# A change to a kernel

A Trainium2 kernel in raw Bass for eight cores. Each change is traced through the code before it is run; then its result is given, and at the end why.

## The inputs

From the reference program:

~~~python
D_MODEL = 1024
BATCH = 16
SEQ = 2048
DEPTH = 2
N_META = 16
BLOCK = 128
PAD_FRONT = BLOCK - N_META
ATT_HEADS = 8
ATT_KV_HEADS = 2
ATT_HEAD_DIM = 64
ATT_WIDTH = ATT_HEADS * ATT_HEAD_DIM
ATT_KV_WIDTH = ATT_KV_HEADS * ATT_HEAD_DIM
WINDOW = 128
N_BUCKETS = 32
MAX_EXACT = N_BUCKETS // 2
MAX_DISTANCE = 128
RET_HEADS = 4
RET_HEAD_DIM = 128
RET_WIDTH = RET_HEADS * RET_HEAD_DIM
ROT_BASE = 10000.0
CONV_WIDTH = 512
CONV_K = 3
N_BRANCH = 3
BRANCH_WIDTH = 512
SPLITS = (ATT_WIDTH, ATT_KV_WIDTH, ATT_KV_WIDTH, ATT_WIDTH,
          RET_WIDTH, RET_WIDTH, RET_WIDTH, RET_WIDTH,
          CONV_WIDTH, CONV_WIDTH, CONV_WIDTH, CONV_WIDTH,
          N_BRANCH * D_MODEL)
PROJ_WIDTH = 8448
RMS_EPS = 1e-6
GN_EPS = 1e-6
NEG_INF = -1e30
kernel_name = "hybrid_gated_swa_retention_shortconv"
def setup_inputs(seed: int = 0) -> dict:
    key = jax.random.key(seed)
    ks = jax.random.split(key, 10)
    f32 = jnp.float32
    x = jax.random.normal(ks[0], (BATCH, SEQ, D_MODEL), f32)
    meta_tokens = jax.random.normal(ks[1], (N_META, D_MODEL), f32)
    rel_bias = 0.1 * jax.random.normal(ks[2], (N_BUCKETS, ATT_HEADS), f32)
    norm_pre = 1.0 + 0.01 * jax.random.normal(ks[3], (DEPTH, D_MODEL), f32)
    w_in = jax.random.normal(ks[4], (DEPTH, D_MODEL, PROJ_WIDTH), f32) * (D_MODEL ** -0.5)
    conv_w = jax.random.normal(ks[5], (DEPTH, CONV_K, CONV_WIDTH), f32) * (CONV_K ** -0.5)
    attn_sinks = 0.5 * jax.random.normal(ks[6], (DEPTH, ATT_HEADS), f32)
    w_branch = jax.random.normal(ks[7], (DEPTH, N_BRANCH, BRANCH_WIDTH, D_MODEL), f32) * (BRANCH_WIDTH ** -0.5)
    w_out = jax.random.normal(ks[8], (DEPTH, D_MODEL, D_MODEL), f32) * (D_MODEL ** -0.5)
    norm_post = 1.0 + 0.01 * jax.random.normal(ks[9], (DEPTH, D_MODEL), f32)
    return {"x": x, "meta_tokens": meta_tokens, "rel_bias": rel_bias, "norm_pre": norm_pre,
            "w_in": w_in, "conv_w": conv_w, "attn_sinks": attn_sinks, "w_branch": w_branch,
            "w_out": w_out, "norm_post": norm_post}
~~~

## The kernel

This version passes the check below. Parts that the changes do not touch are left out, as marked.

~~~python
import math
from contextlib import ExitStack
import numpy as np
import concourse.bass as bass
import concourse.mybir as mybir
from concourse.bass_utils import run_bass_kernel_spmd
F32 = mybir.dt.float32
BF16 = mybir.dt.bfloat16
I32 = mybir.dt.int32
ALU = mybir.AluOpType
AF = mybir.ActivationFunctionType
AX = mybir.AxisListType
D = 1024
PW = 8448
NM = 16
NEG = -1.0e30
# ... lines 17 to 23 left out
class Buf:
    __slots__ = ("name", "writers", "readers")
    def __init__(self, name=""):
        self.name = name
        self.writers = {}
        self.readers = {}
# ... lines 30 to 34 left out
class Op:
    __slots__ = ("eng", "fn", "waits", "signal", "dma", "order", "sigval", "end")
# ... lines 37 to 44 left out
class Rec:
# ... lines 46 to 49 left out
    def transpose(self, *a, **k):
        self.calls.append(lambda e: e.transpose(*a, **k))
# ... lines 52 to 55 left out
    def tensor_copy(self, *a, **k):
        self.calls.append(lambda e: e.tensor_copy(*a, **k))
    def tensor_tensor(self, *a, **k):
        self.calls.append(lambda e: e.tensor_tensor(*a, **k))
    def tensor_scalar(self, *a, **k):
        self.calls.append(lambda e: e.tensor_scalar(*a, **k))
# ... lines 62 to 71 left out
    def memset(self, *a, **k):
        self.calls.append(lambda e: e.memset(*a, **k))
    def reciprocal(self, *a, **k):
        self.calls.append(lambda e: e.reciprocal(*a, **k))
    def dma_start(self, *a, **k):
        self.calls.append(lambda e: e.dma_start(*a, **k))
    def wait_ge(self, *a, **k):
        self.calls.append(lambda e: e.wait_ge(*a, **k))
# ... lines 80 to 83 left out
class Sched:
# ... lines 85 to 95 left out
    def add(self, eng, fn, reads=(), writes=(), dma=None, end=0.0):
        rec = Rec()
        fn(rec)
        op = Op()
        op.eng = eng
        op.fn = rec.play
        op.waits = []
        op.signal = False
        op.dma = dma
        op.sigval = None
        op.end = end
        if dma is not None:
            dma.count += 16
            op.order = dma.count
        else:
            self.ncomp[eng] += 1
            op.order = self.ncomp[eng]
        seen = self.seen[eng]
        best = {}
        for d in self.deps(reads, writes):
            if d.dma is None and d.eng == "pe" and eng == "pe" and dma is None:
                continue
            if d.dma is not None and d.dma.group and d.dma is dma:
                continue
            key = id(d.dma) if d.dma is not None else d.eng
            order = (1 << 60) if (d.dma is not None and d.dma.group) else d.order
            if seen.get(key, -1) >= order:
                continue
            seen[key] = order
            best[key] = d
        for d in best.values():
            op.waits.append(d)
            d.signal = True
        mykey = id(dma) if dma is not None else eng
        for b in writes:
            if b.readers:
                b.writers = {mykey: op}
                b.readers = {}
            else:
                b.writers[mykey] = op
        for b in reads:
            b.readers[mykey] = op
        self.q[eng].append(op)
        return op
    def emit(self, block, sems):
# ... lines 141 to 148 left out
        for eng in ENGS:
            ops = self.q[eng]
            def body(e, ops=ops, eng=eng):
                for op in ops:
                    for d in op.waits:
                        if d.dma is not None:
                            e.wait_ge(d.dma.sem, d.dma.count if d.dma.group else d.order)
# ... lines 156 to 158 left out
                    if op.dma is not None:
                        ins.then_inc(op.dma.sem, 16)
# ... lines 161 to 163 left out
class Tok:
    __slots__ = ("n", "wait")
    def __init__(self, n=1):
        self.n = n
        self.wait = []
class Pool:
    def __init__(self, items, name):
        self.free = list(items)
        self.name = name
        self.wait = []
        for it in self.free:
            it.pool = self
class Alloc:
    __slots__ = ("pool",)
    def __init__(self, pool):
        self.pool = pool
class Req:
    __slots__ = ("alts", "reads", "writes", "pools", "dma", "slack", "nbytes")
    def __init__(self, alts, reads=(), writes=(), pools=(), dma=None, slack=None, nbytes=0):
        self.alts = alts
        self.reads = list(reads)
        self.writes = list(writes)
        self.pools = pools
        self.dma = dma
        self.slack = slack
        self.nbytes = nbytes
# ... lines 190 to 201 left out
class Weaver:
    def __init__(self, S):
        self.S = S
# ... lines 205 to 211 left out
    def spawn(self, gen, prio, name=""):
        self.n += 1
        f = Flow(gen, prio, self.n, name)
        self.open[self.n] = name
        self.step(f, None)
    def hit(self, tok):
        tok.n -= 1
        if tok.n == 0:
            w, tok.wait = tok.wait, []
            for f in w:
                self.step(f, None)
    def put(self, *items):
        for it in items:
            p = it.pool
            if p.wait:
                f = p.wait.pop(0)
                self.step(f, it)
            else:
                p.free.append(it)
    def step(self, f, val):
        while True:
# ... lines 233 to 238 left out
            if isinstance(r, Tok):
                if r.n <= 0:
                    continue
                r.wait.append(f)
                return
            if isinstance(r, Alloc):
# ... lines 245 to 248 left out
                r.pool.wait.append(f)
# ... lines 250 to 262 left out
        return sorted(pool.free, key=self.avail)[k]
    def est(self, r):
# ... lines 265 to 269 left out
        for p, k in need.items():
            if len(p.free) < k:
                return None
            tp = max(tp, sorted(self.avail(i) for i in p.free)[k - 1] + LAT)
        ds = list(self.S.deps(r.reads, r.writes))
        for a in r.alts:
# ... lines 276 to 280 left out
            for d in ds:
                x = d.end + (lat if (d.eng != eng or d.dma is not None) else (0.0 if eng == "pe" else 0.06))
# ... lines 283 to 287 left out
    def run(self):
        while self.live:
# ... lines 290 to 299 left out
            _, f, (t0, a) = pick
# ... lines 301 to 304 left out
            for p in r.pools:
                it = self.pick(p)
                p.free.remove(it)
                got.append(it)
            eng, fn, dur = a
            if r.dma is not None:
# ... lines 311 to 313 left out
                self.bus = start + r.nbytes / rate
# ... lines 315 to 320 left out
                    self.gaps[f.name] = self.gaps.get(f.name, 0.0) + t0 - self.t["pe"]
                self.t[eng] = end
                self.busy[eng] += dur
            w = r.writes + [it.b for it in got]
            self.S.add(eng, (lambda e, fn=fn, got=got: fn(e, *got)) if got else fn, r.reads, w, r.dma, end)
            self.step(f, got)
# ... lines 327 to 341 stand in the diff
    nf = np.maximum(n, 1).astype(np.float32)
    large = 16 + (np.log(nf / np.float32(16)) / np.float32(math.log(128 / 16)) * np.float32(16)).astype(np.int32)
    large = np.minimum(large, 31)
    return np.where(n < 16, n, large)
def bucket_runs():
    bk = t5_bucket_np(np.arange(128))
    runs = []
    d = 16
    while d < 128:
        e = d
        while e + 1 < 128 and bk[e + 1] == bk[d]:
            e += 1
        runs.append((int(bk[d]), d, e))
        d = e + 1
    return runs
def host_consts(npos):
    half = 64
    lin = np.linspace(0.0, 1.0, half, dtype=np.float32)
    theta = (np.float32(1.0) / np.power(np.float32(10000.0), lin)).astype(np.float32)
    pos = np.arange(npos).astype(np.float32)
    ang = (pos[None, :] * theta[:, None]).astype(np.float32)
    cos = np.cos(ang).astype(np.float32)
    sin = np.sin(ang).astype(np.float32)
    rot = np.stack([np.concatenate([cos, cos], 0), np.concatenate([sin, -sin], 0)], axis=1)
    lg = np.array(LG)
    i = np.arange(128, dtype=np.float64)
    cf = np.zeros((128, 528), np.float32)
    jj = np.arange(128)[:, None]
    ii = np.arange(128)[None, :]
    for h in range(4):
        cf[:, h * 128:(h + 1) * 128] = (ii >= jj) / G128[h]
        cf[:, 512 + h] = np.exp(-i * lg[h]) * (128.0 ** -0.5)
        cf[:, 516 + h] = GN_EPS * np.exp(-2.0 * i * lg[h]) / (G128[h] ** 2)
    ident = np.eye(128, dtype=np.float32)
    return np.ascontiguousarray(rot, dtype=np.float32), cf, ident
W_TILES = [
# ... lines 378 to 382 left out
for _d in range(8):
    W_TILES.append(("m%d" % _d, [(5376 + g * 1024 + _d * 128, 5376 + g * 1024 + (_d + 1) * 128) for g in G_ORDER]))
def tile_plan():
    plan = {}
    off = 0
    for nm, rs in W_TILES:
        n = sum(b - a for a, b in rs)
        plan[nm] = (8, n, off)
        off += 8 * 128 * n
    for q in range(4):
        plan["b%d" % q] = (12, 256, off)
        off += 12 * 128 * 256
    for h in range(2):
        plan["o%d" % h] = (8, 512, off)
        off += 8 * 128 * 512
    return plan, off
def pack_weights(w_in, w_branch, w_out):
    depth = w_in.shape[0]
    plan, total = tile_plan()
    out = np.empty((depth, total), np.float32)
    for l in range(depth):
        for nm, rs in W_TILES:
            kc, n, off = plan[nm]
            t = np.concatenate([w_in[l][:, a:b] for a, b in rs], axis=1)
            out[l, off:off + 1024 * n] = t.reshape(8, 128, n).transpose(1, 0, 2).ravel()
        for q in range(4):
            kc, n, off = plan["b%d" % q]
            t = w_branch[l][:, :, q * 256:(q + 1) * 256].reshape(12, 128, n)
            out[l, off:off + 12 * 128 * n] = t.transpose(1, 0, 2).ravel()
        for h in range(2):
            kc, n, off = plan["o%d" % h]
# ... lines 414 to 419 stand in the diff
    nc = bass.Bass("TRN2", target_bir_lowering=False)
    S = Sched()
    W = Weaver(S)
    SL = nblk * 128
    nck = nblk // NB
    CW = NB * 128
    plan, total = tile_plan()
    def din(name, shape):
        return nc.dram_tensor(name, list(shape), F32, kind="ExternalInput").ap()
    x_d = din("x", [nseq, SL, D])
    meta_d = din("meta_tokens", [NM, D])
# ... lines 431 to 437 stand in the diff
    cf_d = din("c_f32", [128, 528])
    id_d = din("c_ident", [128, 128])
    out_d = nc.dram_tensor("out", [nseq, SL, D], F32, kind="ExternalOutput").ap()
    wb_h = nc.dram_tensor("w_bf16", [depth, total], BF16)
    xs_d = nc.dram_tensor("xs", [max(depth - 1, 1), nseq, SL, D], F32).ap()
    xm_d = nc.dram_tensor("xm", [max(depth - 1, 1), NM, D], F32).ap()
    G_h = nc.dram_tensor("Gscr", [8, 128, 384], F32)
    es = ExitStack()
    with es:
        cnt = [0]
        def sb(shape, dt, name):
            cnt[0] += 1
            nm = "%s_%d" % (name, cnt[0])
            return TB(es.enter_context(nc.sbuf_tensor(nm, list(shape), dt)), Buf(nm))
        def sem(name):
            cnt[0] += 1
            return es.enter_context(nc.semaphore("%s_%d" % (name, cnt[0])))
        def dsem(name, group=False):
            return DmaSem(sem(name), group)
        def pool(n, shape, dt, name, nsem=0):
            items = [sb(shape, dt, name) for _ in range(n)]
            for it in items:
                it.sems = [dsem("d_" + name) for _ in range(nsem)]
# ... lines 461 to 463 left out
        for k in range(8):
            ps_items.append(TB(es.enter_context(nc.psum_tensor("ps%d" % k, [128, 512], F32)), Buf("ps%d" % k)))
        PS = Pool(ps_items, "psum")
        cf = sb([128, 528], F32, "cf")
        ident = sb([128, 128], BF16, "ident")
        maskT = cf.t[:, 0:512]
        gk_tok = cf.t[:, 512:516]
        epsT = cf.t[:, 516:520]
        bias = sb([128, 8, 256], BF16, "bias")
        sink = sb([128, depth * 8], F32, "sink")
        nsink = sb([128, depth * 8], F32, "nsink")
        wcv = sb([128, depth, 3, 4], F32, "wcv")
        gpre = sb([128, D], F32, "gpre")
        gpost = sb([128, D], F32, "gpost")
        gsem = [dsem("d_g") for _ in range(2)]
        rot = sb([128, 2, CW], F32, "rot")
        rot_sem = dsem("d_rot")
        rotm = sb([128, 2, NM], F32, "rotm")
# ... lines 482 to 484 left out
        hTm_p = pool(1, [128, 8, NM], BF16, "hTm")
        c4 = pool(8, [128, 4, CW], BF16, "c4")
        c4m = pool(9, [128, 4, NM], BF16, "c4m")
        Vm = sb([NM, 1, 512], BF16, "Vm")
        kT = sb([128, 2, 128 + CW], BF16, "kT")
        kTm = sb([128, 2, NM], BF16, "kTm")
        Vx = sb([128, NB + 1, 2, 65], BF16, "Vx")
        Vxm = sb([NM, 1, 2, 65], BF16, "Vxm")
        u = sb([128, 4, 2 + CW], BF16, "u")
        um = sb([128, 4, 2 + NM], BF16, "um")
        p_p = pool(2, [128, 4, 256], BF16, "p")
# ... lines 496 to 503 left out
        tm_p = pool(8, [128, CW], BF16, "tm")
        y_p = pool(3, [128, 512], BF16, "y")
        is_p = pool(2, [128, 512], BF16, "isT")
        kt_p = pool(2, [128, 512], BF16, "ktok")
        cc_p = pool(2, [128, CW], BF16, "cc")
        f_p = pool(12, [128, 512], F32, "f")
# ... lines 510 to 556 stand in the diff
            m.l, m.s, m.k, m.meta, m.W, m.nb, m.T = l, None, -1, True, NM, 1, NM
            m.full = l < depth - 1
            cs = []
            for s in range(nseq):
                for k in range(nck):
                    c = Chunk()
                    c.l, c.s, c.k, c.meta, c.W, c.nb, c.T = l, s, k, False, CW, NB, 128
                    c.full = True
                    cs.append(c)
            layers.append((m, cs))
        groups = []
        chunks = []
        for m, cs in layers:
            groups.append([m, cs[0]])
            groups.extend([c] for c in cs[1:])
            chunks.extend([m] + cs)
        for i, c in enumerate(chunks):
            c.i = i
            c.hT_ok = Tok(c.nb)
            c.q_ok = Tok(4)
            c.kv_ok = Tok(5 if not c.meta else 4)
            c.ag_ok = Tok(4)
            c.rk_ok = Tok(4)
            c.rq_ok = Tok(4)
            c.rv_ok = Tok(c.nb)
            c.rg_ok = Tok(4)
            c.br_ok = [Tok(c.nb), Tok(c.nb), Tok(4)]
            c.S_done = Tok(2 * c.nb)
            c.att_n = 2 * c.nb
            c.PV_done = Tok(2 * c.nb)
            c.u_done = Tok(4)
            c.ret_n = 2 * c.nb - 1 if c.meta else 2 * c.nb
            c.Yb = [None] * (c.nb + 1)
            c.Yb_ok = [Tok() for _ in range(c.nb + 1)]
            c.Y_done = Tok()
            c.tm = {}
            c.tm_ok = {(d, g): Tok() for d in range(8) for g in range(3)}
            c.mx_ok = Tok(8)
            c.x_ok = [Tok() for _ in range(c.nb)]
            c.stored = [Buf("xs_%d_%d" % (i, b)) for b in range(c.nb)]
            c.rot_ok = Tok()
            c.rot_n = 8
            c.rot_done = Tok(8)
# ... lines 600 to 602 left out
        gp_ok = [Tok() for _ in range(depth)]
        gp_free = [Tok(sum(c.nb for c in chunks if c.full and c.l == l)) for l in range(depth)]
# ... lines 605 to 613 left out
        def dve(fn, n, reads, writes=(), pools=(), dur=None):
            return Req([("dve", fn, t_dps(n) if dur is None else dur)], reads, writes, pools)
        def act(fn, n, reads, writes=(), pools=(), ptr=0):
            return Req([("act", fn, t_act(n, ptr))], reads, writes, pools)
        def either(fa, fd, n, reads, writes=(), pools=(), nd=None):
            return Req([("act", fa, t_act(n)), ("dve", fd, t_dps(n if nd is None else nd))], reads, writes, pools)
        def copy_alts(out, in_, n, reads, writes, pools=()):
            return either(lambda e: e.copy(out=out, in_=in_), lambda e: e.tensor_copy(out=out, in_=in_), n, reads, writes, pools)
        def rsqrt(dst, src, tmp, rw):
            n = dst.shape[1]
            a, b, c = (tmp.t[0:dst.shape[0], k * n:(k + 1) * n] for k in range(3))
            ai = tmp.t.bitcast(I32)[0:dst.shape[0], 0:n]
# ... lines 626 to 628 left out
                      n, bufs, [tmp.b], dur=q)
            yield dve(lambda e: e.tensor_scalar(out=dst.bitcast(I32), in0=ai, scalar1=-1.0, scalar2=1597463007.0,
                                                op0=ALU.mult, op1=ALU.add), n, bufs, bufs, dur=q)
            for _ in range(2):
                yield dve(lambda e: e.tensor_tensor(out=a, in0=dst, in1=dst, op=ALU.mult), n, bufs, bufs, dur=q)
                yield dve(lambda e: e.tensor_tensor(out=b, in0=a, in1=src, op=ALU.mult), n, bufs, bufs, dur=q)
                yield dve(lambda e: e.tensor_scalar(out=c, in0=b, scalar1=-0.5, scalar2=1.5, op0=ALU.mult, op1=ALU.add),
# ... lines 636 to 649 stand in the diff
                    dst = slot.t[:, 0:sz]
                    if first:
                        src = bass.AP(wp_h, l * total + off, [[sz, 128], [1, sz]])
                        yield Req([("pool", lambda e: e.dma_start(out=dst, in_=src), 0.0)], [], [slot.b], dma=slot.sems[0],
                                  nbytes=sz * 256)
                        bb = wb_b.setdefault((l, nm), Buf("wb"))
                        bsrc = bass.AP(wb_h, l * total + off, [[sz, 128], [1, sz]])
                        box = w_tok(gi, nm)
                        box[1] = slot
                        yield Req([("sp", lambda e: e.dma_start(out=bsrc, in_=dst), 0.0)], [slot.b], [bb], dma=slot.sems[2],
                                  nbytes=sz * 256)
                        W.hit(box[0])
                    else:
                        bsrc = bass.AP(wb_h, l * total + off, [[sz, 128], [1, sz]])
                        yield Req([("sp", lambda e: e.dma_start(out=dst, in_=bsrc), 0.0)], [wb_b[(l, nm)]], [slot.b],
                                  dma=slot.sems[1], nbytes=sz * 256)
# ... lines 666 to 671 stand in the diff
            kc, n, off = plan[nm]
            slot = box[1]
            return slot, slot.t[:, 0:kc * n].rearrange("p (a b) -> p a b", a=kc)
        def load_x(c, b, it, s_):
            r = c.T
            if c.l == 0:
                src = meta_d if c.meta else x_d[c.s, (c.k * NB + b) * 128:(c.k * NB + b + 1) * 128, :]
# ... lines 679 to 683 left out
            return Req([("sp", lambda e: e.dma_start(out=it.t[0:r, :], in_=src), 0.0)], rd, [it.b], dma=s_, nbytes=r * 4096)
        def norm_flow():
            lay = -1
            for c in chunks:
                if c.l != lay:
                    lay = c.l
                    yield Req([("sp", lambda e, l=lay: e.dma_start(out=gpre.t[:], in_=npre_d[l:l + 1, :].broadcast_to([128, D])), 0.0)],
                              [], [gpre.b], dma=gsem[0], nbytes=1 << 19)
                    yield dve(lambda e: e.tensor_scalar(out=gpre.t[:], in0=gpre.t[:], scalar1=32.0, scalar2=None, op0=ALU.mult),
                              1024, [gpre.b], [gpre.b])
                c.hT = yield Alloc(hTm_p if c.meta else hT_p)
                r = c.T
                for b0 in range(0, c.nb, 2):
# ... lines 697 to 699 left out
                    for b in bs:
                        if c.l > 0:
                            yield by_key[(c.l - 1, c.s, c.k)].x_ok[b]
                        it = yield Alloc(x_p)
                        yield load_x(c, b, it, it.sems[0])
                        xs.append(it)
                    st = yield Alloc(sm_p)
                    tmp = yield Alloc(sm_p)
                    hs = []
                    for j in range(nbb):
                        hh = yield Alloc(h_p)
                        hs.append(hh)
# ... lines 712 to 714 left out
                    yield dve(lambda e: e.tensor_scalar(out=st.t[0:r, 2:2 + nbb], in0=st.t[0:r, 0:nbb], scalar1=1024.0 * RMS_EPS,
                                                        scalar2=None, op0=ALU.add), 2, [st.b], [st.b], dur=0.16)
                    yield from rsqrt(st.t[0:r, 4:4 + nbb], st.t[0:r, 2:2 + nbb], tmp, [st.b])
                    for j in range(nbb):
                        hh = hs[j]
                        yield dve(lambda e, j=j, hh=hh: e.scalar_tensor_tensor(
                            out=hh.t[0:r, :], in0=xs[j].t[0:r, :], scalar=st.t[0:r, 4 + j:5 + j], in1=gpre.t[0:r, :],
                            op0=ALU.mult, op1=ALU.mult), 1100, [xs[j].b, st.b, gpre.b], [hh.b])
                        W.put(xs[j])
                        W.spawn(norm_out(c, bs[j], hh), 2, "norm_out")
# ... lines 725 to 888 left out
        def load_rot(c):
# ... lines 890 to 896 left out
            yield Req([("sp", lambda e: e.dma_start(out=rot.t[:], in_=rot_d[:, :, p0:p0 + CW]), 0.0)], [], [rot.b], dma=rot_sem,
                      nbytes=1 << 19)
            W.hit(c.rot_ok)
        def proj_flow():
            for gi, grp in enumerate(groups):
# ... lines 902 to 950 left out
                for c in grp:
                    c.V = Vm if c.meta else (yield Alloc(c4))
                    for b in range(c.nb):
                        (ps,) = yield Req([("pe", lambda e, ps, c=c, b=b: proj_tok(c, slot, wv, b, 0, 512, 0, ps)(e), t_mm(8, 512))],
                                          [slot.b, c.hT.b], pools=(PS,), slack=0.15)
                        W.spawn(ev_rv(c, b, ps), 1, "ev_rv")
                    W.spawn(ret_state(c), 0, "ret_state")
                    if c.full:
                        W.spawn(ret_out(c), 0, "ret_out")
                W.put(slot)
                for nm in ("ag", "rg"):
                    slot, wv = yield from w_take(gi, nm)
                    for c in grp:
                        if not c.full:
                            continue
                        dst = yield Alloc(c4m if c.meta else c4)
                        if nm == "ag":
# ... lines 968 to 970 left out
                        for ct in range(4):
                            (ps,) = yield proj(c, slot, wv, ct * 128)
                            W.spawn(ev_gate(c, ct, ps, dst, c.ag_ok if nm == "ag" else c.rg_ok), 1, "ev_gate")
                    W.put(slot)
                for c in grp:
                    W.spawn(halo(c), 1, "halo")
                wcc, vcc = yield from w_take(gi, "cc")
                wcx, vcx = yield from w_take(gi, "cx")
                for c in grp:
                    for ct in range(4):
                        (ps,) = yield proj(c, wcc, vcc, ct * 128)
                        W.spawn(ev_cc(c, ct, ps), 1, "ev_cc")
                        (ps,) = yield proj(c, wcx, vcx, ct * 128)
                        W.spawn(ev_cx(c, ct, ps), 1, "ev_cx")
                W.put(wcc, wcx)
                slot, wv = yield from w_take(gi, "cg")
                for c in grp:
                    if not c.full:
                        continue
                    c.cga = yield Alloc(c4m if c.meta else c4)
                    for ct in range(4):
                        (ps,) = yield proj(c, slot, wv, ct * 128)
                        W.spawn(ev_gate(c, ct, ps, c.cga, c.cg_ok), 1, "ev_gate")
                W.put(slot)
                slot, wv = yield from w_take(gi, "cb")
                for c in grp:
                    if not c.full:
                        continue
                    for ct in range(4):
                        (ps,) = yield proj(c, slot, wv, ct * 128)
                        W.spawn(ev_cb(c, ct, ps), 1, "ev_cb")
                W.put(slot)
                for d in range(8):
                    slot, wv = yield from w_take(gi, "m%d" % d)
                    for c in grp:
                        if not c.full:
                            continue
                        for i, g in enumerate(G_ORDER):
                            (ps,) = yield proj(c, slot, wv, i * 128)
                            W.spawn(ev_tm(c, d, g, ps), 1, "ev_tm")
                    W.put(slot)
                for c in grp:
                    W.put(c.hT)
# ... lines 1014 to 1024 stand in the diff
                for k in range(4):
                    ins = e.transpose(out=v[:, k * r:(k + 1) * r], in_=ya.t[0:r, k * 128:(k + 1) * 128], identity=ident.t[0:r, 0:r])
# ... lines 1027 to 1033 stand in the diff
            W.put(ps)
            W.hit(c.br_ok[0])
        def attn_half(c, b, g, ya, done):
            r = c.T
            first = (not c.meta) and c.k == 0 and b == 0
            if c.meta:
                kv, k0, nk, kbs = kTm, 0, NM, [(0, NM, Vxm, 0)]
                b0 = 128
            elif first:
                kv, k0, nk, kbs = kT, 128 - NM, 128 + NM, [(0, NM, Vx, 0), (NM, 128, Vx, 1)]
                b0 = 128 - NM
# ... lines 1045 to 1050 stand in the diff
                    for hh in range(2):
                        p0 = hh * 64
                        sl = g if hh == 0 else 1 - g
                        ins = e.matmul(sc[hh].t[0:r, cc * 256:cc * 256 + nk],
                                       lhsT=c.qT.t[p0:p0 + 64, 2 * g + cc, b * 128:b * 128 + r],
                                       rhs=kv.t[p0:p0 + 64, sl, k0:k0 + nk], start=True, stop=True)
                return ins
            s0, s1 = yield Req([("pe", fn, t_mm(2, 256) + 0.1)], [c.qT.b, kv.b], pools=(PS, PS))
            sc = (s0, s1)
            W.hit(c.S_done)
# ... lines 1061 to 1068 stand in the diff
                    out=ss.t[0:r, :, 0:nk], in0=sc[hh].t[0:r, :].rearrange("p (a b) -> p a b", a=2)[:, :, 0:nk],
                    in1=bias.t[0:r, 4 * g + hh:4 * g + hh + 3:2, b0:b0 + nk], op=ALU.add), 2 * nk, [sc[hh].b, bias.b], pools=(ssb_p,))
                W.put(sc[hh])
                ss2.append(ss)
            for hh in range(2):
                yield dve(lambda e: e.tensor_reduce(out=st.t[0:r, 2 * hh:2 * hh + 2], in_=ss2[hh].t[0:r, :, 0:nk], axis=AX.X, op=ALU.max),
                          2 * nk, [ss2[hh].b], [st.b], dur=t_dsb(2 * nk))
            yield dve(lambda e: e.scalar_tensor_tensor(
                out=st.t[0:r, 20:24].rearrange("p (a b) -> p b a", a=2), in0=st.t[0:r, 0:4].rearrange("p (b a) -> p b a", b=2),
                scalar=-1.0, in1=nsink.t[0:r, c.l * 8 + 4 * g:c.l * 8 + 4 * g + 4].rearrange("p (a b) -> p b a", a=2),
                op0=ALU.mult, op1=ALU.min), 4, [st.b, nsink.b], [st.b], dur=0.18)
            for j in range(4):
                hh, cc = j % 2, j // 2
                yield act(lambda e: e.activation(out=p.t[0:r, j, 0:nk], in_=ss2[hh].t[0:r, cc, 0:nk], func=AF.Exp, scale=1.0,
                                                 bias=st.t[0:r, 20 + j:21 + j]), nk, [ss2[hh].b, st.b], [p.b], ptr=1)
            W.put(*ss2)
            yield dve(lambda e: e.tensor_tensor(out=st.t[0:r, 4:8], in0=st.t[0:r, 20:24],
                                                in1=sink.t[0:r, c.l * 8 + 4 * g:c.l * 8 + 4 * g + 4], op=ALU.add),
                      4, [st.b, sink.b], [st.b], dur=0.16)
            yield act(lambda e: e.activation(out=st.t[0:r, 8:12], in_=st.t[0:r, 4:8], func=AF.Exp), 4, [st.b], [st.b])
            def fnt(e, ps):
                v = ps.t.bitcast(BF16)
                for j in range(4):
                    for i, (o, n, _, _) in enumerate(kbs):
# ... lines 1093 to 1095 left out
            (ps,) = yield Req([("pe", fnt, t_mm(8, 128))], [p.b, ident.b], pools=(PS,))
            W.put(p)
            pT = yield Alloc(pT_p)
            if c.meta or first:
                for i, (o, n, _, _) in enumerate(kbs):
# ... lines 1101 to 1112 left out
            (ps,) = yield Req([("pe", fnv, t_mm(8, 65))], [pT.b, (Vxm if c.meta else Vx).b], pools=(PS,))
# ... lines 1114 to 1116 left out
            yield dve(lambda e: e.tensor_tensor(out=st.t[0:r, 12:16].unsqueeze(2), in0=ov[:, :, 64:65],
                                                in1=st.t[0:r, 8:12].unsqueeze(2), op=ALU.add), 4, [ps.b, st.b], [st.b], dur=0.2)
            yield dve(lambda e: e.reciprocal(out=st.t[0:r, 16:20], in_=st.t[0:r, 12:16]), 4, [st.b], [st.b], dur=0.2)
            yield dve(lambda e: e.tensor_tensor(out=ya.t[0:r, g * 256:(g + 1) * 256].rearrange("p (g c) -> p g c", g=4),
                                                in0=ov[:, :, 0:64],
                                                in1=st.t[0:r, 16:20].unsqueeze(2).broadcast_to([r, 4, 64]), op=ALU.mult),
# ... lines 1123 to 1184 left out
        def ret_out(c):
# ... lines 1186 to 1198 left out
            yield dve(lambda e: e.tensor_tensor(
                out=mv.t[0:r, 0:n].rearrange("p (a b) -> p a b", b=4), in0=var.rearrange("p (a b) c -> p a (b c)", b=4),
                in1=epsT[0:r].unsqueeze(1).broadcast_to([r, c.nb, 4]), op=ALU.add), n, [st.b, cf.b], [mv.b], dur=0.18)
            tmp = yield Alloc(sm_p)
            yield from rsqrt(mv.t[0:r, 16:16 + n], mv.t[0:r, 0:n], tmp, [mv.b])
            W.put(tmp)
            left = Tok(c.nb)
            for b in range(c.nb):
                W.spawn(ret_fin(c, b, osb[b], st, mv, left), 0, "ret_fin")
            yield left
            W.put(st, mv)
        def ret_block(c, b, st, osb, fin):
# ... lines 1211 to 1216 left out
            (ps,) = yield Req([("pe", fn, t_mm(4, 128))], [c.krT.b, c.qrT.b], pools=(PS,))
            iT = yield Alloc(is_p)
            pv = ps.t[0:r, :].rearrange("p (h c) -> p h c", h=4)[:, :, 0:r]
            iv = iT.t[0:r, :].rearrange("p (h c) -> p h c", h=4)[:, :, 0:r]
            yield dve(lambda e: e.tensor_tensor(out=iv, in0=pv, in1=maskT[0:r].rearrange("p (h c) -> p h c", h=4)[:, :, 0:r],
                                                op=ALU.mult), 512, [ps.b, cf.b], [iT.b])
# ... lines 1223 to 1235 left out
            (ps,) = yield Req([("pe", fn2, t_mm(8, 128))], [iT.b, c.V.b, c.qrT.b] + ([yb.b] if cross else []), pools=(PS,))
# ... lines 1237 to 1240 left out
            (o,) = yield act(lambda e, o: e.copy(out=o.t[0:r, :], in_=ps.t[0:r, :]), 512, [ps.b], pools=(f_p,))
            W.put(ps)
            osb[b] = o
            bn = yield Alloc(sm_p)
# ... lines 1245 to 1253 left out
        def ret_fin(c, b, o, st, mv, left):
            r = c.T
            yr = yield Alloc(y_p)
            for h in range(4):
                k = b * 4 + h
                yield dve(lambda e, h=h, k=k: e.tensor_scalar(
                    out=yr.t[0:r, h * 128:(h + 1) * 128], in0=o.t[0:r, h * 128:(h + 1) * 128],
                    scalar1=st.t[0:r, 2 * k:2 * k + 1], scalar2=mv.t[0:r, 16 + k:17 + k], op0=ALU.subtract, op1=ALU.mult),
# ... lines 1262 to 1267 stand in the diff
                    ins = e.transpose(out=v[:, k * r:(k + 1) * r], in_=yr.t[0:r, k * 128:(k + 1) * 128], identity=ident.t[0:r, 0:r])
# ... lines 1269 to 1275 stand in the diff
            W.put(ps)
            W.hit(c.br_ok[1])
        def mix(c, d, g, ps, pg, ok):
            n = c.W
            tm = c.tm[(d, g)]
            (x,) = yield dve(lambda e, x: e.scalar_tensor_tensor(out=x.t[:, 0:n], in0=tm.t[:, 0:n], scalar=1.0, in1=ps.t[:, 0:n],
                                                                 op0=ALU.add, op1=ALU.mult), n, [tm.b, ps.b], pools=(f_p,))
# ... lines 1283 to 1285 left out
        def mix_sum(c, d, pg, ok2, ok3):
# ... lines 1287 to 1289 left out
            yield Req([("pool", lambda e: e.tensor_tensor(out=pg[a].t[:, 0:n], in0=pg[a].t[:, 0:n], in1=pg[b].t[:, 0:n], op=ALU.add),
# ... lines 1291 to 1294 left out
            yield Req([("pool", lambda e: e.tensor_tensor(out=dst, in0=pg[a].t[:, 0:n], in1=pg[e_].t[:, 0:n], op=ALU.add),
# ... lines 1296 to 1298 left out
        def load_gpost():
            for l in range(depth):
                if l:
                    yield gp_free[l - 1]
                yield Req([("sp", lambda e: e.dma_start(out=gpost.t[:], in_=npost_d[l:l + 1, :].broadcast_to([128, D])), 0.0)],
                          [], [gpost.b], dma=gsem[1], nbytes=1 << 19)
                yield dve(lambda e: e.tensor_scalar(out=gpost.t[:], in0=gpost.t[:], scalar1=32.0, scalar2=None, op0=ALU.mult),
                          1024, [gpost.b], [gpost.b])
                W.hit(gp_ok[l])
        def out_flow():
            for gi, grp in enumerate(groups):
                cs = [c for c in grp if c.full]
                for c in cs:
                    yield c.tm_ok[(0, G_ORDER[0])]
                    c.mx = []
                    for _ in range(2):
                        c.mx.append((yield Alloc(c4m if c.meta else c4)))
                for q in range(4):
                    slot, wv = yield from w_take(gi, "b%d" % q)
                    for dd in range(2):
                        d = 2 * q + dd
                        for c in cs:
                            pg = {}
                            ok2, ok3 = Tok(2), Tok(3)
                            for i, g in enumerate(G_ORDER):
# ... lines 1324 to 1331 left out
                                (ps,) = yield Req([("pe", fn, t_mm(4, c.W))], [slot.b, br.b], pools=(PS,))
                                W.spawn(mix_both(c, d, g, ps, pg, ok2, ok3, i), 1, "mix")
                            W.spawn(mix_sum(c, d, pg, ok2, ok3), 1, "mix_sum")
# ... lines 1335 to 1339 left out
                for c in cs:
                    yield c.mx_ok
                    for b0 in range(0, c.nb, 2):
# ... lines 1343 to 1346 left out
                        for j, b in enumerate(bs):
                            for half in range(2):
# ... lines 1349 to 1355 left out
                                W.spawn(out_ev(c, ps, sq, j, half, zs, ev), 1, "out_ev")
                        W.spawn(out_fin(c, bs, sq, zs, ev), 1, "out_fin")
# ... lines 1358 to 1371 left out
        def copy_alts_f(ps, r):
            return Req([("act", lambda e, z: e.copy(out=z.t[0:r, :], in_=ps.t[0:r, :]), t_act(512)),
                        ("dve", lambda e, z: e.tensor_copy(out=z.t[0:r, :], in_=ps.t[0:r, :]), t_dps(512))], [ps.b], [], (f_p,))
        def out_fin(c, bs, sq, zs, ev):
# ... lines 1376 to 1379 left out
            yield dve(lambda e: e.scalar_tensor_tensor(out=sq.t[0:r, 4:4 + nbb].unsqueeze(2), in0=sv[:, :, 0:1],
                                                       scalar=16.0 * 1024.0 * RMS_EPS, in1=sv[:, :, 1:2], op0=ALU.add, op1=ALU.add),
                      4, [sq.b], [sq.b], dur=0.16)
            tmp = yield Alloc(sm_p)
# ... lines 1384 to 1386 left out
            for j, b in enumerate(bs):
                xr = yield Alloc(x_p)
                yield load_x(c, b, xr, xr.sems[0])
                for half in range(2):
                    z = zs[(j, half)]
                    hs = slice(half * 512, (half + 1) * 512)
                    yield dve(lambda e, z=z, j=j, hs=hs: e.scalar_tensor_tensor(
                        out=z.t[0:r, :], in0=z.t[0:r, :], scalar=sq.t[0:r, 8 + j:9 + j], in1=gpost.t[0:r, hs],
                        op0=ALU.mult, op1=ALU.mult), 512, [z.b, sq.b, gpost.b], [z.b])
                    yield Req([("pool", lambda e, z=z, hs=hs, xr=xr: e.tensor_tensor(out=xr.t[0:r, hs], in0=z.t[0:r, :], in1=xr.t[0:r, hs],
                                                                              op=ALU.add), t_pool(512)),
                               ("dve", lambda e, z=z, hs=hs, xr=xr: e.tensor_tensor(out=xr.t[0:r, hs], in0=z.t[0:r, :], in1=xr.t[0:r, hs],
                                                                             op=ALU.add), t_dsb(512) + 0.4)], [z.b, xr.b], [xr.b])
                    W.put(z)
                last = c.l == depth - 1
                rows = slice((c.k * NB + b) * 128, (c.k * NB + b + 1) * 128)
                if last:
                    dst = out_d[c.s, rows, :]
                    ob = Buf("out")
                    out_bs.append(ob)
# ... lines 1407 to 1409 left out
                yield Req([("sp", lambda e, xr=xr, dst=dst: e.dma_start(out=dst, in_=xr.t[0:r, :]), 0.0)], [xr.b], [ob],
                          dma=xr.sems[1], nbytes=r * 4096)
                W.put(xr)
                W.hit(c.x_ok[b])
                W.hit(gp_free[c.l])
            W.put(sq)
        namesA = [nm for nm, _ in W_TILES]
# ... lines 1417 to 1423 stand in the diff
        W.run()
        LAST[0] = W
        S.add("sp", lambda e: e.wait_ge(sems["sp"], 0), reads=out_bs)
        SBUF_LEFT[0] = nc.sbuf_bytes_remaining
        with nc.allow_non_contiguous_dma(reason="small constant loads"):
            with nc.Block() as block:
                S.emit(block, sems)
# ... lines 1431 to 1438 left out
def kernel(x, meta_tokens, rel_bias, norm_pre, w_in, conv_w, attn_sinks, w_branch, w_out, norm_post):
    x = np.ascontiguousarray(np.asarray(x, dtype=np.float32))
    B, SL, _ = x.shape
    depth = int(np.asarray(norm_pre).shape[0])
    nseq = B // N_CORES
    nc = _get_program((nseq, SL // 128, depth))
    rot, cf, ident = host_consts(NM + SL)
    shared = {
        "meta_tokens": np.ascontiguousarray(np.asarray(meta_tokens, np.float32)),
# ... lines 1448 to 1454 stand in the diff
    }
    in_maps = []
    for c in range(N_CORES):
        m = dict(shared)
        m["x"] = x[c * nseq:(c + 1) * nseq]
        in_maps.append(m)
    res = run_bass_kernel_spmd(nc, in_maps, core_ids=list(range(N_CORES)))
    return np.concatenate([np.asarray(r["out"]) for r in res.results], axis=0).astype(np.float32)
~~~

## The check

Each version is built for the chip and then run in the instruction-level simulator with its race detector on. The run must end, and the outputs must be finite and agree with the reference within bounds. A version can fail by a data race, a semaphore race, a deadlock, NaN or inf, wrong values, a read of memory that it has not written, or a refusal by the build. The simulator fills memory that was never written with NaN and refuses most reads of bytes that still belong to an earlier tile.

## Change 1, to the kernel above

~~~diff
--- before.py
+++ after.py
@@ -327,15 +327,15 @@
         if self.open:
             raise RuntimeError("flows left waiting: " + ", ".join(sorted(set(self.open.values()))))
 def t_act(n, ptr=0):
-    return 0.19 + n * 0.000833 + 0.09 * ptr
+    return 0.17 + n * 0.00082 + 0.08 * ptr
 def t_dps(n):
     return (n + 150) / 960.0
 def t_dsb(n):
-    return (n + 70) / 960.0
+    return (n + 110) / 960.0
 def t_pool(n):
     return 0.1 + n * 0.0023
 def t_mm(k, n):
-    return k * max(0.066, n / 1950.0 + 0.003)
+    return k * max(0.098, n / 2230.0 + 0.003)
 def t5_bucket_np(d):
     d = np.asarray(d)
     n = np.maximum(d, 0)
@@ -414,6 +414,9 @@
             t = w_out[l][:, h * 512:(h + 1) * 512].reshape(8, 128, n)
             out[l, off:off + 8 * 128 * n] = t.transpose(1, 0, 2).ravel()
     return out
+def pack_conv(conv_w):
+    w = np.asarray(conv_w, np.float32)
+    return np.ascontiguousarray(w.reshape(w.shape[0], 3, 4, 128).transpose(3, 0, 1, 2).reshape(128, -1))
 class Chunk:
     pass
 def build_program(nseq=2, nblk=16, depth=2):
@@ -431,7 +434,7 @@
     relb_d = din("rel_bias", [32, 8])
     npre_d = din("norm_pre", [depth, D])
     wp_h = nc.dram_tensor("w_packed", [depth, total], F32, kind="ExternalInput")
-    convw_d = din("conv_w", [depth, 3, 512])
+    convw_d = din("conv_w", [128, depth * 12])
     sinks_d = din("attn_sinks", [depth, 8])
     npost_d = din("norm_post", [depth, D])
     rot_d = din("c_rot", [128, 2, NM + SL])
@@ -510,47 +513,47 @@
         sm_p = pool(12, [128, 48], F32, "sm")
         d_init = dsem("d_init", group=True)
         d_ident = dsem("d_ident")
-        bst = f_p.free[:2]
-        Lr, rbT = f_p.free[2], f_p.free[3]
+        su = [f_p.free.pop() for _ in range(4)]
+        bst = su[:2]
+        Lr, rbT = su[2:]
+        d_rb = dsem("d_rb")
         d_G = dsem("d_G", group=True)
         d_b = [dsem("d_b") for _ in range(2)]
         G_b = Buf("G")
-        S.add("sp", lambda e: e.dma_start(out=rbT.t[0:8, 0:32], in_=relb_d.rearrange("b h -> h b")), writes=[rbT.b], dma=d_init)
-        S.add("sp", lambda e: e.dma_start(out=cf.t[:], in_=cf_d), writes=[cf.b], dma=d_init)
-        S.add("sp", lambda e: e.dma_start(
+        S.add("act", lambda e: e.dma_start(out=rbT.t[0:8, 0:32], in_=relb_d.rearrange("b h -> h b")), writes=[rbT.b], dma=d_rb)
+        S.add("act", lambda e: e.dma_start(out=rotm.t[:], in_=rot_d[:, :, 0:NM]), writes=[rotm.b], dma=d_init)
+        S.add("act", lambda e: e.dma_start(out=cf.t[:], in_=cf_d), writes=[cf.b], dma=d_init)
+        S.add("act", lambda e: e.dma_start(
             out=sink.t[:], in_=sinks_d.rearrange("l h -> (l h)").rearrange("(o n) -> o n", o=1).broadcast_to([128, depth * 8])),
             writes=[sink.b], dma=d_init)
-        for l in range(depth):
-            for k in range(3):
-                S.add("sp", lambda e, l=l, k=k: e.dma_start(
-                    out=wcv.t[:, l, k, :], in_=convw_d[l, k].rearrange("(c p) -> p c", p=128)),
-                    writes=[wcv.b], dma=d_init)
-        S.add("sp", lambda e: e.dma_start(out=rotm.t[:], in_=rot_d[:, :, 0:NM]), writes=[rotm.b], dma=d_init)
+        S.add("act", lambda e: e.dma_start(out=wcv.t[:].rearrange("p a b c -> p (a b c)"), in_=convw_d), writes=[wcv.b], dma=d_init)
         S.add("pool", lambda e: e.dma_start(out=ident.t[:], in_=id_d), writes=[ident.b], dma=d_ident)
-        S.add("dve", lambda e: e.tensor_scalar(out=nsink.t[:], in0=sink.t[:], scalar1=-1.0, scalar2=None, op0=ALU.mult),
-              reads=[sink.b], writes=[nsink.b])
-        S.add("dve", lambda e: e.memset(Lr.t[0:8, :], NEG), writes=[Lr.b])
-        for d in range(16):
-            S.add("dve", lambda e, d=d: e.tensor_copy(out=Lr.t[0:8, 255 - d:256 - d], in_=rbT.t[0:8, d:d + 1]),
-                  reads=[rbT.b], writes=[Lr.b])
-        for (bk, dlo, dhi) in bucket_runs():
-            n = dhi - dlo + 1
-            S.add("dve", lambda e, bk=bk, dhi=dhi, n=n: e.tensor_copy(
-                out=Lr.t[0:8, 255 - dhi:255 - dhi + n], in_=rbT.t[0:8, bk:bk + 1].broadcast_to([8, n])),
-                reads=[rbT.b], writes=[Lr.b])
-        S.add("sp", lambda e: e.dma_start(
-            out=bass.AP(G_h, 0, [[128 * 384, 8], [384, 128], [1, 384]]),
-            in_=bass.AP(Lr.t, 0, [[512, 8], [0, 128], [1, 384]])), reads=[Lr.b], writes=[G_b], dma=d_G)
-        for h in range(8):
-            st = bst[h % 2]
-            S.add("sp", lambda e, h=h, st=st: e.dma_start(
-                out=st.t[:, 0:256], in_=bass.AP(G_h, h * 128 * 384 + 127, [[383, 128], [1, 256]])),
-                reads=[G_b], writes=[st.b], dma=d_b[h % 2])
-            S.add("dve", lambda e, h=h, st=st: e.tensor_copy(out=bias.t[:, h, :], in_=st.t[:, 0:256]),
-                  reads=[st.b], writes=[bias.b])
         S.add("dve", lambda e: e.memset(Vx.t[:], 1.0), writes=[Vx.b])
         S.add("dve", lambda e: e.memset(Vxm.t[:], 1.0), writes=[Vxm.b])
         S.add("dve", lambda e: e.memset(um.t[:], 0.0), writes=[um.b])
+        bias_ok = Tok()
+        def setup():
+            yield Req([("dve", lambda e: e.tensor_scalar(out=nsink.t[:], in0=sink.t[:], scalar1=-1.0, scalar2=None, op0=ALU.mult), 0.2)],
+                      [sink.b], [nsink.b])
+            yield Req([("pool", lambda e: e.memset(Lr.t[0:8, :], NEG), 0.5)], [], [Lr.b])
+            for d in range(16):
+                yield Req([("pool", lambda e: e.tensor_copy(out=Lr.t[0:8, 255 - d:256 - d], in_=rbT.t[0:8, d:d + 1]), 0.15)],
+                          [rbT.b], [Lr.b])
+            for (bk, dlo, dhi) in bucket_runs():
+                n = dhi - dlo + 1
+                yield Req([("pool", lambda e: e.tensor_copy(out=Lr.t[0:8, 255 - dhi:255 - dhi + n],
+                                                            in_=rbT.t[0:8, bk:bk + 1].broadcast_to([8, n])), 0.15)], [rbT.b], [Lr.b])
+            yield Req([("sp", lambda e: e.dma_start(
+                out=bass.AP(G_h, 0, [[128 * 384, 8], [384, 128], [1, 384]]),
+                in_=bass.AP(Lr.t, 0, [[512, 8], [0, 128], [1, 384]])), 0.0)], [Lr.b], [G_b], dma=d_G, nbytes=6 << 20)
+            for h in range(8):
+                st = bst[h % 2]
+                yield Req([("sp", lambda e: e.dma_start(
+                    out=st.t[:, 0:256], in_=bass.AP(G_h, h * 128 * 384 + 127, [[383, 128], [1, 256]])), 0.0)],
+                    [G_b], [st.b], dma=d_b[h % 2], nbytes=1 << 17)
+                yield Req([("pool", lambda e: e.tensor_copy(out=bias.t[:, h, :], in_=st.t[:, 0:256]), 0.5)], [st.b], [bias.b])
+            W.put(*bst, Lr, rbT)
+            W.hit(bias_ok)
         layers = []
         for l in range(depth):
             m = Chunk()
@@ -636,14 +639,19 @@
                           n, bufs, bufs, dur=q)
                 yield dve(lambda e: e.tensor_tensor(out=dst, in0=dst, in1=c, op=ALU.mult), n, bufs, bufs, dur=q)
         wb_b = {}
+        done_cast = []
+        last_cast = []
+        d_cast = [dsem("d_cast") for _ in range(4)]
         w_box = {}
         def w_tok(grp, nm):
             return w_box.setdefault((grp, nm), [Tok(), None])
         def loader(ring, names):
             for gi, grp in enumerate(groups):
                 l = grp[0].l
-                first = len(grp) > 1
+                first = len(grp) > 1 and l == 0
                 for nm in names:
+                    if l:
+                        yield cast_ok[(l, nm)]
                     kc, n, off = plan[nm]
                     sz = kc * n
                     slot = yield Alloc(ring)
@@ -666,6 +674,22 @@
                         box = w_tok(gi, nm)
                         box[1] = slot
                         W.hit(box[0])
+        cast_ok = {(l, nm): Tok() for l in range(depth) for nm in plan}
+        def caster():
+            for l in range(1, depth):
+                for nm in namesA + namesB:
+                    gi = (l - 1) * (len(groups) // depth) + 1
+                    g_, k_ = divmod(len(done_cast), len(W_TILES) // 2)
+                    done_cast.append(nm)
+                    yield w_tok(min(gi + g_, l * (len(groups) // depth) - 1), W_TILES[2 * k_ + 1][0])[0]
+                    kc, n, off = plan[nm]
+                    sz = kc * n
+                    bb = wb_b.setdefault((l, nm), Buf("wb"))
+                    yield Req([("pool", lambda e: e.dma_start(out=bass.AP(wb_h, l * total + off, [[sz, 128], [1, sz]]),
+                                                              in_=bass.AP(wp_h, l * total + off, [[sz, 128], [1, sz]])), 0.0)],
+                              last_cast[-4:-3], [bb], dma=d_cast[len(done_cast) % 4], nbytes=sz * 256)
+                    last_cast.append(bb)
+                    W.hit(cast_ok[(l, nm)])
         def w_take(gi, nm):
             box = w_tok(gi, nm)
             yield box[0]
@@ -1014,11 +1038,13 @@
         def attn(c, b):
             yield c.q_ok
             yield c.kv_ok
+            yield bias_ok
             ya = yield Alloc(y_p)
             done = Tok(2)
             for g in range(2):
                 W.spawn(attn_half(c, b, g, ya, done), 0, "attn_half")
             yield done
+            yield c.ag_ok
             r = c.T
             def fn(e, ps):
                 v = ps.t.bitcast(BF16)
@@ -1027,7 +1053,6 @@
                 return ins
             (ps,) = yield Req([("pe", fn, t_mm(4, 128))], [ya.b, ident.b], pools=(PS,))
             W.put(ya)
-            yield c.ag_ok
             src = ps.t.bitcast(BF16)[:, 0:4 * r].rearrange("p (a b) -> p a b", a=4)
             dst = c.sag.t[:, :, b * 128:b * 128 + r]
             yield dve(lambda e: e.tensor_tensor(out=dst, in0=src, in1=dst, op=ALU.mult), 4 * r, [ps.b, c.sag.b], [c.sag.b])
@@ -1045,6 +1070,8 @@
             else:
                 kv, k0, nk, kbs = kT, b * 128, 256, [(0, 128, Vx, b), (128, 128, Vx, b + 1)]
                 b0 = 0
+            st = yield Alloc(sm_p)
+            p = yield Alloc(p_p)
             def fn(e, s0, s1):
                 sc = (s0, s1)
                 for cc in range(2):
@@ -1061,8 +1088,6 @@
             c.att_n -= 1
             if c.att_n == 0:
                 W.put(c.qT)
-            st = yield Alloc(sm_p)
-            p = yield Alloc(p_p)
             ss2 = []
             for hh in range(2):
                 (ss,) = yield dve(lambda e, ss: e.tensor_tensor(
@@ -1262,6 +1287,7 @@
                     64, [o.b, st.b, mv.b], [yr.b])
             W.put(o)
             W.hit(left)
+            yield c.rg_ok
             def fn(e, ps):
                 v = ps.t.bitcast(BF16)
                 for k in range(4):
@@ -1269,7 +1295,6 @@
                 return ins
             (ps,) = yield Req([("pe", fn, t_mm(4, 128))], [yr.b, ident.b], pools=(PS,))
             W.put(yr)
-            yield c.rg_ok
             src = ps.t.bitcast(BF16)[:, 0:4 * r].rearrange("p (a b) -> p a b", a=4)
             dst = c.srg.t[:, :, b * 128:b * 128 + r]
             yield dve(lambda e: e.tensor_tensor(out=dst, in0=src, in1=dst, op=ALU.mult), 4 * r, [ps.b, c.srg.b], [c.srg.b])
@@ -1417,7 +1442,9 @@
         namesB = ["b%d" % q for q in range(4)] + ["o0", "o1"]
         W.spawn(loader(ringA, namesA), 1, "loadA")
         W.spawn(loader(ringB, namesB), 2, "loadB")
+        W.spawn(setup(), 0, "setup")
         W.spawn(load_gpost(), 1, "gpost")
+        W.spawn(caster(), 3, "cast")
         W.spawn(norm_flow(), 1, "norm")
         W.spawn(proj_flow(), 5, "proj")
         W.spawn(out_flow(), 1, "out")
@@ -1448,7 +1475,7 @@
         "rel_bias": np.ascontiguousarray(np.asarray(rel_bias, np.float32)),
         "norm_pre": np.ascontiguousarray(np.asarray(norm_pre, np.float32)),
         "w_packed": pack_weights(np.asarray(w_in, np.float32), np.asarray(w_branch, np.float32), np.asarray(w_out, np.float32)),
-        "conv_w": np.ascontiguousarray(np.asarray(conv_w, np.float32)),
+        "conv_w": pack_conv(conv_w),
         "attn_sinks": np.ascontiguousarray(np.asarray(attn_sinks, np.float32)),
         "norm_post": np.ascontiguousarray(np.asarray(norm_post, np.float32)),
         "c_rot": rot, "c_f32": cf, "c_ident": ident,
~~~

### Trace

1. The hunks, in order.
 - `t_act`, `t_dsb`, `t_mm`: time estimates used by the weaver.
 - `pack_conv`: host repack of `conv_w`. `convw_d` becomes `[128, depth * 12]`.
 - Setup: four `f_p` tiles are popped into `su`; `d_rb` is new; constant loads move to the `act` queue; `Lr`, `G_h`, `bias` and `nsink` work moves into a flow `setup()`, mostly on `pool`, ending in `bias_ok`.
 - `loader`: `first` needs `l == 0`; later layers wait on `cast_ok`.
 - `caster`: DRAM-to-DRAM casting DMAs on `pool`, semaphores `d_cast[0..3]`.
 - `attn`: waits on `bias_ok`, and on `c.ag_ok` before its transpose. `ret_fin`: the same with `c.rg_ok`.
 - `attn_half`: `st` and `p` are allocated before the scores.
 - Two spawns, and the host key `conv_w`.

2. Time estimates. Can a new order break a dependency? `S.add` computes waits from the buffers as each operation is added, and each dependency is an operation added earlier. Queues keep add order, so engine queues cannot form a cycle through these waits. The exception is a group semaphore, which waits for the final count. `d_init` receives its four DMAs (`rotm`, `cf`, `sink`, `wcv`: 64) before `W.run()`, each without a computed wait; `d_G` receives one. No group waits for something behind its waiter.

3. Convolution weights. The old load put `convw[l, k, c*128+p]` at `wcv[p, l, k, c]`. `pack_conv` reshapes to (l, 3, 4, 128) and transposes by (3, 0, 1, 2), giving (p, l, k, c) flattened to 12 per layer. `wcv` is `[128, depth, 3, 4]`, flattened by `"p a b c -> p (a b c)"`. Same element at each place; depth 2 gives 24 columns on both sides.

4. Constant loads on `act`. The Trainium skill says DMAs from ACT are hardware-generated and that cast is a feature reserved to GpSimd; these are all F32 to F32. `ident`, which casts, stays on `pool`. `rbT` uses `d_rb`, one increment of 16, so its readers wait for 16 and nothing else meets that wait.

5. Setup on `pool`. Late binding: is `h` or `d` stale inside the lambdas? `S.add` runs `fn(rec)` at once, and the generator advances only afterwards at `self.step(f, got)`, so each call records its own value. `Lr` is memset over `[0:8, :]` before the 16 single columns and the bucket runs. Same-engine dependencies are skipped only for `pe`, so each pool copy waits on its predecessor's semaphore through `Lr.b`. All operands are SBUF, which suits an engine that cannot access PSUM. `rbT.b` orders the first read after its DMA.

6. `G_h` and `bias`. The broadcast store reads `Lr.b` and writes `G_b`; each of eight loads reads `G_b`. For h=0 the load goes to `bst[0]` with `d_b[0]` at 16; h=2 writes the same tile after its pool reader, which itself waited for 16, so the value 32 cannot mix with 16. h=7 ends `d_b[1]` at 64. `bias` columns 0..7 are all written before `bias_ok`. `attn` passes `yield bias_ok` before spawning halves, so `bias.b` and `nsink.b` already have writers when read.

7. The four popped `f_p` tiles. Could another flow take one meanwhile? They leave `free` by `pop()` before any flow starts, and return at `W.put(*bst, Lr, rbT)`. Later writers depend on the recorded readers of those buffers. Until then eight tiles remain, and `setup` itself allocates nothing, so it always finishes.

8. Caster semaphores. For cast i, `len(done_cast)` is i+1, so it uses `d_cast[(i+1) % 4]`. `last_cast[-4:-3]` is empty for lengths 0 to 3; at length 4 it is element 0, in general i-4. Cast 0 uses `d_cast[1]`; cast 4 uses `d_cast[1]` and reads cast 0's buffer, so it issues only after 16 has arrived. Cast 8 waits for 32. Each increment is ordered behind the previous one on that semaphore, so a loader's wait for 16 has one meaning. This also heeds the skill's warning on two in-flight DMAs sharing a semaphore.

9. Caster data. F32 source to BF16 destination is a cast, and the queue is GpSimd, as required. Regions are `l * total + off` with size `128 * sz`, the extent that the old store wrote and the load reads. All ordinary rows are whole contiguous runs. The slots cannot be read early: the layer-1 loader yields `cast_ok[(l, nm)]`, hit after the cast is recorded, then reads `wb_b[(l, nm)]`, which makes it wait for the DMA. Layer 0 still fills its own entries through `first` in group 0.

10. Caster and loader as flows. Can they wait on each other? The caster waits on load tokens of groups capped at `l * (len(groups) // depth) - 1`, which for l=1 lies in layer 0. Layer-0 loads skip `cast_ok`. The tile index `2 * k_ + 1` has `k_` below `len(W_TILES) // 2`, so it is in range. If a layer had a single group, the cap gives group 0. The token may have two waiters, and `hit` steps both. The loader yields `cast_ok` before `Alloc(ring)`, so it holds no slot. `namesA` and `namesB` exist before the spawn. No cycle.

11. `attn` holding `ya` until `ag_ok`. `y_p` has three tiles, shared with `ret_fin`, which now holds `yr` until `rg_ok`. Can three attention blocks starve what produces `ag_ok`? That token comes from `proj_flow` after weight `ag`, a PSUM bank, an `Alloc(c4)` and an `f_p` tile; none takes `y_p` directly. Indirectly, `c4` has eight tiles. A fourth attention block without `ya` keeps `c.qT`. At `ag` the current chunk may hold `qT`, `krT`, `qrT`, `V`, and the previous one `sag`, `srg`, `cga` and two mix tiles, so the allocation can block.

12. That block must be released without `y_p`. `ret_block` takes `is_p`, `f_p`, `sm_p`, not `y_p`, so the current chunk's retention can finish with its operands while `attn` waits. The previous chunk has its own `ag_ok` and `rg_ok`, since projection proceeded past them, so its holders of `y_p` drain. The residual risk is a previous `ret_fin` asking for `y_p` only after the current attention blocks took all three. Between its `rg` and the next chunk lie `cc`, `cx`, `cg`, `cb` and eight `m` tiles, and `ret_out` runs at priority 0 against projection's 5, so this looks unlikely. Lines 902 to 950, including where attention is spawned, are left out, so it is not excluded.

13. In the first group there are no earlier chunks: `qT`, `krT`, `qrT`, `V`, `sag`, `srg` make six of eight, so both gates open. The meta chunk uses `c4m`. For `rg`, a waiting `ret_fin` implies that its chunk's retention blocks are done. Moving the waits also means that no PSUM bank is held while a gate is pending, which loosens PSUM.

14. `st` and `p` first. Three blocks give at most six halves holding `st` out of twelve `sm_p`; two of them hold `p`. Those two need score banks, `ssb_p` and `pT_p`, and no further `sm_p`, so they finish and free both. `S_done` merely comes later, and nothing before the current `ag` is printed as waiting on the current `S_done`. `st` is written before its reads as before, since only its allocation moved.

15. Weighing. Data, layouts and semaphore counts close: the riskiest new access is the layer-1 load from `wb_h`, closed by `yield cast_ok[(l, nm)]` with `wb_b[(l, nm)]` as a read. The one open possibility is a flow stall over `y_p` and `c4` caught at build time, which needs an unlikely order. The forecast is a pass.

Verdict before the run: it passes the check (chance of passing: 83 in 100).

### Result

The version passed the check.

## Why change 1 passed

A near version failed with a semaphore race:

~~~text
SemaphoreRace: SP (I-38803) waits for semaphore $139 d_cast_145 >= 16, which can be met by Pool (I-36359) (incremented it to 16) and also by Pool (I-36602) (incremented it to 96): on hardware the wait may pass after either.
~~~

From that version to this one:

~~~diff
--- before.py
+++ after.py
@@ -641,4 +641,5 @@
         wb_b = {}
         done_cast = []
+        last_cast = []
         d_cast = [dsem("d_cast") for _ in range(4)]
         w_box = {}
@@ -687,5 +688,6 @@
                     yield Req([("pool", lambda e: e.dma_start(out=bass.AP(wb_h, l * total + off, [[sz, 128], [1, sz]]),
                                                               in_=bass.AP(wp_h, l * total + off, [[sz, 128], [1, sz]])), 0.0)],
-                              [], [bb], dma=d_cast[len(done_cast) % 4], nbytes=sz * 256)
+                              last_cast[-4:-3], [bb], dma=d_cast[len(done_cast) % 4], nbytes=sz * 256)
+                    last_cast.append(bb)
                     W.hit(cast_ok[(l, nm)])
         def w_take(gi, nm):
~~~

The easiest place to break was the sharing of four semaphores by all the casts: `dma=d_cast[len(done_cast) % 4]`. The casts are DMAs on one Pool queue, and sharing that queue does not order their increments of one semaphore: the Trainium skill's DMA page says that two DMAs in flight on one semaphore can satisfy a wait early.

The passing version gives each cast `last_cast[-4:-3]` as a read. Cast i appends its buffer after being recorded, so from the fifth cast on the slice holds the buffer of cast i-4, which used the same semaphore. The scheduler turns that read into a wait for cast i-4's full count before cast i issues. Each increment of 16 therefore follows the one before it, and a loader's wait for 16 has one source.

The near version differs only in `[]` for that read and in having neither the `last_cast` list nor the append. Its message names the result: SP waits for `d_cast_145 >= 16`, and either of two Pool DMAs can meet it, one counted to 16 and one to 96, that is the sixth on that semaphore. The rule comes from the message and the skill page.

On a chip. No chip run of this version is shown, and a pass in the simulator leaves that open.

The trace in hindsight. The forecast was right. Step 8 decided it: it took cast 4 as waiting on cast 0's buffer and cast 8 as waiting for 32, which is what the code gives.



Steps 11 and 12 left a possible stall over `y_p` and `c4` open, resting partly on left-out projection lines and on the guess "this looks unlikely". The pass settles that the tested build and its order do not stall; no run at another size is shown.

To carry over. When DMAs rotate over a few semaphores and a wait takes less than the final count, check that each one issues only after the previous DMA on its semaphore has completed, or after the waits that do not count it; sharing a queue does not order their increments of that semaphore.
